# A change to a kernel

A Trainium2 kernel in Tile. Each change is traced through the code before it is run; then its result is given, and at the end why.

## The inputs

From the reference program:

~~~python
D_MODEL = 1024
BATCH = 1
SEQ = 256
DEPTH = 2
ATT_HEAD_DIM = 64
ATT_HEADS = D_MODEL // ATT_HEAD_DIM
ATT_WIDTH = ATT_HEADS * ATT_HEAD_DIM
ROT_DIM = ATT_HEAD_DIM // 4
ROPE_THETA = 500000.0
MOBA_BLOCK = 256
MOBA_TOPK = 3
MOBA_Q_CHUNK = 16
SSM_EXPAND = 2
D_INNER = SSM_EXPAND * D_MODEL
SSM_HEAD_DIM = 64
SSM_HEADS = D_INNER // SSM_HEAD_DIM
SSM_GROUPS = 8
SSM_STATE = 128
SSM_CONV = 4
SSM_CHUNK = 256
XBC_DIM = D_INNER + 2 * SSM_GROUPS * SSM_STATE
D_FF = 4 * D_MODEL
ALPHA = (2 * DEPTH) ** 0.25
BETA = (8 * DEPTH) ** -0.25
LN_EPS = 1e-5
RMS_EPS = 1e-5
IN_SPLITS = (ATT_WIDTH, ATT_WIDTH, ATT_WIDTH, D_INNER, XBC_DIM, SSM_HEADS, D_MODEL, D_MODEL)
IN_WIDTH = sum(IN_SPLITS)
kernel_name = 'moba_ssd_gated_hybrid_deepnorm'
_drawn_inputs = setup_inputs
def setup_inputs(seed: int = 0) -> dict:
    key = jax.random.key(seed)
    ks = jax.random.split(key, 20)
    f32 = jnp.float32
    def nrm(k, shape, scale):
        return jax.random.normal(k, shape, f32) * scale
    x = jax.random.normal(ks[0], (BATCH, SEQ, D_MODEL), f32)
    start = jax.random.randint(ks[1], (BATCH, 1), 0, 1024)
    positions = (start + jnp.arange(SEQ)[None, :]).astype(jnp.int32)
    ln1_g = 1.0 + nrm(ks[2], (DEPTH, D_MODEL), 0.02)
    ln1_b = nrm(ks[3], (DEPTH, D_MODEL), 0.02)
    w_in = nrm(ks[4], (DEPTH, D_MODEL, IN_WIDTH), D_MODEL ** -0.5)
    conv_w = nrm(ks[5], (DEPTH, SSM_CONV, XBC_DIM), SSM_CONV ** -0.5)
    conv_b = nrm(ks[6], (DEPTH, XBC_DIM), 0.01)
    u = jax.random.uniform(ks[7], (DEPTH, SSM_HEADS), f32)
    dt0 = jnp.exp(u * (math.log(0.1) - math.log(0.001)) + math.log(0.001))
    dt_bias = dt0 + jnp.log(-jnp.expm1(-dt0))
    a_log = jnp.log(jax.random.uniform(ks[8], (DEPTH, SSM_HEADS), f32, 1.0, 16.0))
    d_skip = 1.0 + nrm(ks[9], (DEPTH, SSM_HEADS), 0.1)
    ssm_norm_w = 1.0 + nrm(ks[10], (DEPTH, D_INNER), 0.02)
    w_attn_proj = nrm(ks[11], (DEPTH, ATT_WIDTH, D_MODEL), BETA * ATT_WIDTH ** -0.5)
    w_ssm_proj = nrm(ks[12], (DEPTH, D_INNER, D_MODEL), BETA * D_INNER ** -0.5)
    w_out = nrm(ks[13], (DEPTH, D_MODEL, D_MODEL), BETA * D_MODEL ** -0.5)
    ln2_g = 1.0 + nrm(ks[14], (DEPTH, D_MODEL), 0.02)
    ln2_b = nrm(ks[15], (DEPTH, D_MODEL), 0.02)
    w_up = nrm(ks[16], (DEPTH, D_MODEL, D_FF), D_MODEL ** -0.5)
    w_down = nrm(ks[17], (DEPTH, D_FF, D_MODEL), BETA * D_FF ** -0.5)
    return {'x': x, 'positions': positions, 'ln1_g': ln1_g, 'ln1_b': ln1_b, 'w_in': w_in,
            'conv_w': conv_w, 'conv_b': conv_b, 'dt_bias': dt_bias, 'a_log': a_log,
            'd_skip': d_skip, 'ssm_norm_w': ssm_norm_w, 'w_attn_proj': w_attn_proj,
            'w_ssm_proj': w_ssm_proj, 'w_out': w_out, 'ln2_g': ln2_g, 'ln2_b': ln2_b,
            'w_up': w_up, 'w_down': w_down}
def setup_inputs(seed=0):
    import zlib
    import numpy as np
    out = dict(_drawn_inputs(seed))
    spreads = {}
    factors = {'conv_b': 8.0, 'd_skip': 5.714, 'ssm_norm_w': 22.735, 'w_attn_proj': 3.102}
    for name, (base, spread) in spreads.items():
        noise = np.random.default_rng([zlib.crc32(name.encode()), seed]).standard_normal(out[name].shape)
        drawn = base * np.exp(spread * noise) if base else spread * noise
        out[name] = __import__('jax').numpy.asarray(drawn.astype(out[name].dtype))
    for name, factor in factors.items():
        out[name] = (out[name] * factor).astype(out[name].dtype)
    return out
~~~

## The kernel

This version passes the check below. Parts that the changes do not touch are left out, as marked.

~~~python
import math
from collections import defaultdict
from contextlib import ExitStack
import numpy as np
import concourse.bass as bass
import concourse.tile as tile
from concourse import mybir
from concourse._compat import with_exitstack
F32 = mybir.dt.float32
F32R = mybir.dt.float32r
I32 = mybir.dt.int32
AF = mybir.ActivationFunctionType
OP = mybir.AluOpType
D = 1024
S = 256
DEPTH = 2
ALPHA = float(np.float32((2 * DEPTH) ** 0.25))
EPS = 1e-5
NEG = -1.0e30
KD = D // 128
CHUNK = 512
NP = 32 * 5 + 16 + 16
HALVES = 185
HALF = 1024
KF = 32
SLOTS = 370
LATE = 79
U_BUFS = 31
Y_BUFS = 4
LOAD_AHEAD = 8
LOW_AHEAD = 4
START = -10
WARM = 10
SS0, SS_STRIDE = 72, 6.75
SS_AT = tuple(int(SS0 + SS_STRIDE * (2 * g + 1)) + 6 for g in range(8))
AT_S = (98, 111, 118, 125, 132, 138, 145, 152)
AT_V = (111, 125, 132, 138, 145, 152, 159, 165)
def _bcast_rows(ap, offset, n):
    return bass.AP(tensor=ap.tensor, offset=ap.offset + offset, ap=[[0, 128], [1, n]])
def _two_pi_pieces(n, bits):
    rest = 2.0 * math.pi
    out = []
    for _ in range(n):
        if rest == 0.0:
            break
        e = math.floor(math.log2(abs(rest)))
        q = 2.0 ** (e - bits + 1)
        p = round(rest / q) * q
        out.append(p)
        rest -= p
    return out
@with_exitstack
def trunk(ctx: ExitStack, tc: tile.TileContext, x, xT, pos, w, pch, hp, lnp, out):
    nc = tc.nc
    PSUM = bass.MemoryType.PSUM
    consts = ctx.enter_context(tc.tile_pool(name="consts", bufs=1))
    sb = ctx.enter_context(tc.tile_pool(name="sb", bufs=1))
    ps = ctx.enter_context(tc.tile_pool(name="ps", bufs=1, space=PSUM))
    dram = ctx.enter_context(tc.tile_pool(name="dram", bufs=1, space=bass.MemoryType.DRAM))
    ctx.enter_context(tc.manual_schedule())
    slots = {}
# ... lines 62 to 65 left out
    W = {}
    def at(s, fn, *a, **k):
        steps[int(s)].append(lambda: fn(*a, **k))
    busy = set()
    def res(s):
        s = int(s)
        while s in busy:
            s += 1
        busy.add(s)
        return s
    def u_tile(name, dt=F32, shape=(128, 2, CHUNK)):
        return sb.tile(list(shape), dt, name=name, tag="u", bufs=U_BUFS)
    def new_acc(name):
        return ps.tile([128, CHUNK], F32, name=name, tag="acc", bufs=4)
    def new_yav(name):
        return ps.tile([128, CHUNK], F32, name=name, tag="yav", bufs=2)
    def new_tmp(name):
        return ps.tile([128, CHUNK], F32, name=name, tag="tmp", bufs=2)
    raws = {}
    HALVED = ((0, 0), (0, 1), (0, 2))
    def pieces(key, only=None):
        if key not in HALVED:
            return (slice(0, HALF),)
        both = (slice(0, 512), slice(512, HALF))
        return both if only is None else both[only:only + 1]
    def load_half(key, only=None):
        L, h = key
        if key not in raws:
            raws[key] = u_tile(f"raw{L}_{h}", shape=(128, HALF))
        for c in (slice(0, HALF),) if only is None else pieces(key, only):
            nc.sync.dma_start(out=raws[key][:, c], in_=w[L * HALVES + h, :, c])
    def high_half(key, only=None):
        L, h = key
        if key not in W:
            W[key] = u_tile(f"whi{L}_{h}", F32R, (128, HALF))
        for c in pieces(key, only):
            nc.scalar.copy(out=W[key][:, c], in_=raws[key][:, c])
    def low_half(key):
        L, h = key
        lo = u_tile(f"wlo{L}_{h}", F32R, (128, HALF))
        raw = raws.pop(key)
        for c in pieces(key):
            nc.vector.tensor_tensor(out=lo[:, c], in0=raw[:, c], in1=W[key][:, c].bitcast(F32), op=OP.subtract)
        W[key] = (W[key], lo)
    def need(L, h, s, early=None):
        low = s - LOW_AHEAD if early is None else early
        lows[low].append((L, h))
        highs[low - 2].append((L, h))
        loads[low - 2 - LOAD_AHEAD].append((L, h))
    def mm3(o, xh, xl, wh, wl, first, last):
        nc.tensor.matmul(o, xh, wh, start=first, stop=False)
        nc.tensor.matmul(o, xh, wl, start=False, stop=False)
        nc.tensor.matmul(o, xl, wh, start=False, stop=last)
    def cols(base, L, h0, src, alloc, nk=KD, outer_from=None, quiet=False):
        g = {}
        outer_from = nk if outer_from is None else outer_from
        def slot(pairs):
            if "o" not in g:
                g["o"] = alloc()
            for low in range(2):
                for t, k in pairs:
                    wt, c = W[L, h0 + k // 2][low], (k % 2) * CHUNK
                    xh, xl, kk = src(k)
                    for j, x in enumerate((xh, xl)[:2 - low]):
                        nc.tensor.matmul(g["o"][t], x[:, kk, t * 128:t * 128 + 128], wt[:, c:c + CHUNK],
                                         start=(k == 0 and not low and not j), stop=(k == nk - 1 and low == 1))
        s = base
        for k in range(0, outer_from):
            if k % 2 == 0:
                need(L, h0 + k // 2, s)
            slots[s] = (slot, [(0, k), (1, k)])
            s += 1
        for t in range(2):
            for k in range(outer_from, nk, 2):
                if t == 0:
                    need(L, h0 + k // 2, s, base - 12 + k if quiet else None)
                slots[s] = (slot, [(t, k), (t, k + 1)])
                s += 1
        return g
    def acc_pair(name):
        def f():
            f.tile = [new_acc(name + "a"), new_acc(name + "b")]
            return f.tile
        return f
    def yav_pair(name):
        def f():
            f.tile = [new_yav(name + "a"), new_yav(name + "b")]
            return f.tile
        return f
    def rows(base, L, h0, k0, accs, src, outer=False):
        def one(t, n, k):
            wh, wl = W[L, h0 + k - k0]
            xh, xl, kk = src(k)
            mm3(accs()[n, t], xh[:, kk, t * 128:t * 128 + 128], xl[:, kk, t * 128:t * 128 + 128],
                wh[:, n * CHUNK:n * CHUNK + CHUNK], wl[:, n * CHUNK:n * CHUNK + CHUNK], k == 0, k == KF - 1)
        def slot(todo):
            for a in todo:
                one(*a)
# ... lines 164 to 177 left out
    ident = consts.tile([128, 128], F32, name="ident")
# ... lines 179 to 181 left out
    cmask = consts.tile([128, 384], F32, name="cmask")
    amask = consts.tile([128, 256], F32, name="amask")
    mhalf = consts.tile([128, 8], F32, name="mhalf")
    ones = consts.tile([128, 128], F32R, name="ones")
    def late_consts():
        nc.gpsimd.memset(cmask, 1.0)
        nc.gpsimd.memset(amask, 0.0)
        for c in (0, 256):
            nc.gpsimd.affine_select(out=cmask[:, c:c + 128], in_=cmask[:, c:c + 128], pattern=[[1, 128]],
                                    compare_op=OP.is_ge, fill=0.0, base=0, channel_multiplier=-1)
        nc.gpsimd.affine_select(out=amask[:, 128:256], in_=amask[:, 128:256], pattern=[[-1, 128]],
                                compare_op=OP.is_ge, fill=NEG, base=0, channel_multiplier=1)
        nc.gpsimd.memset(mhalf, -0.5)
        nc.vector.tensor_scalar(out=ones, in0=ident, scalar1=0.0, scalar2=1.0, op0=OP.mult, op1=OP.add)
# ... lines 196 to 199 left out
    x_tok = consts.tile([128, 2, D], F32, name="x_tok")
    def new_x(name):
        both = sb.tile([128, KD, 2, S], F32R, name=name, tag="xhl", bufs=1)
        return both[:, :, 0, :], both[:, :, 1, :], both
    X = {}
    X[0] = new_x("x0")
    xraw = {}
    def load_x(j):
        a, n = ((0, 1), (1, 1), (2, 2), (4, 2), (6, 2))[j]
        t = u_tile(f"xraw{j}", shape=(128, n, S))
        nc.sync.dma_start(out=t, in_=xT[:, a:a + n, :])
        xraw[a] = t
    def split_x(k, n):
        src = xraw[k]
        hi, lo = (X[0][i][:, k:k + n, :] for i in range(2))
        nc.scalar.copy(out=hi, in_=src)
        nc.vector.tensor_tensor(out=lo, in0=src, in1=hi.bitcast(F32), op=OP.subtract)
    def load_x_tok():
        nc.sync.dma_start(out=x_tok, in_=x.rearrange("(t p) d -> p t d", p=128))
    cos2 = consts.tile([128, 2, 16], F32, name="cos2")
    sin2 = consts.tile([128, 2, 16], F32, name="sin2")
    R = {}
    def rope_load():
        R["posi"] = consts.tile([128, 2], I32, name="posi")
        nc.gpsimd.dma_start(out=R["posi"], in_=pos)
        R["invf"] = consts.tile([128, 8], F32, name="invf")
        for j in range(8):
            nc.gpsimd.memset(R["invf"][:, j:j + 1], float(np.float32(500000.0 ** (-2.0 * j / 16.0))))
        for n in ("ang", "nrev"):
            R[n] = consts.tile([128, 2, 8], F32, name=n)
    def rope_angles():
        posf = consts.tile([128, 2], F32, name="posf")
        ang, nrev, MAGIC = R["ang"], R["nrev"], 12582912.0
        nc.vector.tensor_copy(posf, R["posi"])
        for t in range(2):
            nc.vector.tensor_scalar(out=ang[:, t, :], in0=R["invf"], scalar1=posf[:, t:t + 1], scalar2=None,
                                    op0=OP.mult)
        nc.vector.tensor_scalar(out=nrev, in0=ang, scalar1=1.0 / (2.0 * math.pi), scalar2=MAGIC,
                                op0=OP.mult, op1=OP.add)
        nc.vector.tensor_scalar(out=nrev, in0=nrev, scalar1=MAGIC, scalar2=None, op0=OP.subtract)
    def rope_reduce(a, b):
        ang, nrev = R["ang"], R["nrev"]
        for p in _two_pi_pieces(8, 6)[a:b]:
            nc.vector.scalar_tensor_tensor(out=ang, in0=nrev, scalar=-p, in1=ang, op0=OP.mult, op1=OP.add)
    def rope_sin():
        ang = R["ang"]
        nc.vector.tensor_scalar(out=ang, in0=ang, scalar1=3.1415925, scalar2=-3.1415925, op0=OP.min, op1=OP.max)
        nc.scalar.activation(sin2[:, :, 8:16], ang, AF.Sin)
    def rope_cos():
        ang, nrev = R["ang"], R["nrev"]
        nc.vector.tensor_scalar(out=sin2[:, :, 0:8], in0=sin2[:, :, 8:16], scalar1=-1.0, scalar2=None, op0=OP.mult)
        nc.vector.scalar_tensor_tensor(out=nrev, in0=ang, scalar=-1.0, in1=ang, op0=OP.mult, op1=OP.min)
        nc.vector.tensor_scalar(out=nrev, in0=nrev, scalar1=math.pi / 2, scalar2=None, op0=OP.add)
        for h in range(2):
            nc.scalar.activation(cos2[:, :, 8 * h:8 * h + 8], nrev, AF.Sin)
    def split_psum(s, hi, lo, src):
        nc.scalar.copy(out=hi, in_=src)
        if s is None:
            nc.vector.tensor_tensor(out=lo, in0=src, in1=hi.bitcast(F32), op=OP.subtract)
            return
        at(s, lambda: nc.vector.tensor_tensor(out=lo, in0=src, in1=hi.bitcast(F32), op=OP.subtract))
    def new_T(name):
        return (u_tile(name + "h", F32R, (128, 4, S)), u_tile(name + "l", F32R, (128, 4, S)))
    def transpose_half(s, dst, src, t, j, name):
        tp = new_tmp(name).rearrange("p (k s) -> p k s", k=4)
        for k in range(4):
            nc.tensor.transpose(tp[:, k, :], src[:, k * 128:k * 128 + 128], ident)
        split_psum(s, dst[0][:, j:j + 4, t * 128:t * 128 + 128], dst[1][:, j:j + 4, t * 128:t * 128 + 128], tp)
    def transpose_pair(src, c, name):
        tp = new_tmp(name).rearrange("p (k s) -> p k s", k=2)
        for k in range(2):
            for t in range(2):
                nc.tensor.transpose(tp[:, k, t * 128:t * 128 + 128],
                                    src[:, t, c + k * 128:c + k * 128 + 128], ident)
        return tp
    def rstd_of(dst, src, n):
        nc.gpsimd.tensor_tensor(out=dst, in0=src, in1=mhalf[:, 0:n], op=OP.pow)
    class Norm:
        def __init__(self, name, mix, gb, xn):
            self.name, self.mix, self.gb, self.xn = name, mix, gb, xn
            self.st, self.mv = {}, {}
        def part(self, t, n, bn=True):
            if n == 0:
                self.st[t] = sb.tile([128, 2, 6], F32, name=f"{self.name}st{t}", tag="st", bufs=3)
                self.mv[t] = sb.tile([128, 5], F32, name=f"{self.name}mv{t}", tag="mv", bufs=3)
            xs = x_tok[:, t, n * CHUNK:n * CHUNK + CHUNK]
            nc.vector.scalar_tensor_tensor(out=xs, in0=xs, scalar=ALPHA, in1=self.mix(n, t),
                                           op0=OP.mult, op1=OP.add)
            if bn:
                self.bn(t, n)
        def bn(self, t, n):
            nc.vector.bn_stats(out=self.st[t][:, n, :], in_=x_tok[:, t, n * CHUNK:n * CHUNK + CHUNK])
        def stats(self, t):
            mv = self.mv[t]
            nc.vector.bn_aggr(out=mv[:, 0:2], in_=self.st[t])
            nc.vector.tensor_scalar(out=mv[:, 2:3], in0=mv[:, 1:2], scalar1=EPS, scalar2=None, op0=OP.add)
            rstd_of(mv[:, 3:4], mv[:, 2:3], 1)
        def scale(self, t, ns=(0, 1)):
            mv, gb = self.mv[t], self.gb()
            for n in ns:
                xs = x_tok[:, t, n * CHUNK:n * CHUNK + CHUNK]
                nc.vector.scalar_tensor_tensor(out=xs, in0=xs, scalar=mv[:, 0:1], in1=gb[n][:, 0, :],
                                               op0=OP.subtract, op1=OP.mult)
                nc.vector.scalar_tensor_tensor(out=xs, in0=xs, scalar=mv[:, 3:4], in1=gb[n][:, 1, :],
                                               op0=OP.mult, op1=OP.add)
        def scale_aside(self, t, n):
            mv, gb = self.mv[t], self.gb()
            xs = x_tok[:, t, n * CHUNK:n * CHUNK + CHUNK]
            nc.vector.scalar_tensor_tensor(out=mv[:, 4:5], in0=mv[:, 0:1], scalar=-1.0, in1=mv[:, 3:4],
                                           op0=OP.mult, op1=OP.mult)
            nc.scalar.activation(xs, xs, AF.Identity, scale=mv[:, 3:4], bias=mv[:, 4:5])
            nc.gpsimd.tensor_tensor(out=xs, in0=xs, in1=gb[n][:, 0, :], op=OP.mult)
            nc.gpsimd.tensor_tensor(out=xs, in0=xs, in1=gb[n][:, 1, :], op=OP.add)
            nc.sync.dma_start(out=out[t * 128:t * 128 + 128, n * CHUNK:n * CHUNK + CHUNK], in_=xs)
        def centre(self, t, n):
            xs = x_tok[:, t, n * CHUNK:n * CHUNK + CHUNK]
            nc.vector.scalar_tensor_tensor(out=xs, in0=xs, scalar=self.mv[t][:, 0:1], in1=self.gb()[n][:, 0, :],
                                           op0=OP.subtract, op1=OP.mult)
        def last(self, t, n, eng):
            xs = x_tok[:, t, n * CHUNK:n * CHUNK + CHUNK]
            nc.vector.scalar_tensor_tensor(out=xs, in0=xs, scalar=self.mv[t][:, 3:4], in1=self.gb()[n][:, 1, :],
                                           op0=OP.mult, op1=OP.add)
            eng.dma_start(out=out[t * 128:t * 128 + 128, n * CHUNK:n * CHUNK + CHUNK], in_=xs)
        def turn(self, t, n):
            transpose_half(None, X[self.xn], x_tok[:, t, n * CHUNK:n * CHUNK + CHUNK], t, 4 * n,
                           f"{self.name}x{t}{n}")
    def load_ln(dst, L, which):
        for n in range(2):
            g = u_tile(f"ln{L}{which}{n}")
            for j in range(2):
                nc.gpsimd.dma_start(out=g[:, j, :], in_=_bcast_rows(
                    lnp, ((L * 2 + which) * 2 + j) * D + n * CHUNK, CHUNK))
            dst.append(g)
    def plan_layer(L):
        B = L * SLOTS
        P = {}
        def load_params():
            P["pc"] = sb.tile([128, NP], F32, name=f"pc{L}", tag="pc", bufs=2)
            nc.gpsimd.dma_start(out=P["pc"], in_=pch[L])
            P["hp"] = sb.tile([128, 2, 32], F32, name=f"hpt{L}", tag="hpt", bufs=2)
            nc.gpsimd.dma_start(out=P["hp"], in_=bass.AP(tensor=hp.tensor, offset=hp.offset + L * 64,
                                                         ap=[[0, 128], [32, 2], [1, 32]]))
        at(B - 40 if L else 1, load_params)
        busy.update(B + v + i for v in AT_S for i in range(2))
        xsrc = lambda k: (X[2 * L][0], X[2 * L][1], k)
        def gemm_ct(o, h, half):
            wh, wl = W[L, h]
            for i in range(4):
                k, c = 4 * half + i, (4 * half + i) * 128
                xh, xl, kk = xsrc(k)
                a, b = wh[:, c:c + 128], wl[:, c:c + 128]
                nc.tensor.matmul(o, a, xh[:, kk, :], start=(k == 0), stop=False)
                nc.tensor.matmul(o, a, xl[:, kk, :], start=False, stop=False)
                nc.tensor.matmul(o, b, xh[:, kk, :], start=False, stop=(k == KD - 1))
        def gemm_ct2(o, h, half, src, k0=None, nh=1):
            wh, wl = W[L, h]
            k0 = 4 * half if k0 is None else k0
            end = k0 + 4 == 8 * nh
            def both():
                for i in range(4):
                    x2, kk = src(k0 + i)
                    nc.tensor.matmul(o, wh[:, (4 * half + i) * 128:(4 * half + i) * 128 + 128],
                                     x2[:, kk].rearrange("p j s -> p (j s)"), start=(k0 + i == 0),
                                     stop=(end and i == 3))
            def left():
                for i in range(4):
                    x2, kk = src(k0 + i)
                    nc.tensor.matmul(o[:, 0:S], wl[:, (4 * half + i) * 128:(4 * half + i) * 128 + 128],
                                     x2[:, kk, 0, :], start=False, stop=False)
            for f in (left, both) if k0 % 8 == 4 else (both, left):
                f()
        def take_right(out, o):
            nc.scalar.copy(out=out, in_=o[:, S:2 * S])
        def add_left(out, o):
            nc.vector.tensor_tensor(out=out, in0=o[:, 0:S], in1=out, op=OP.add)
        def dt_slot(half):
            if half == 0:
                P["dtp"] = new_acc(f"dtp{L}")
            gemm_ct(P["dtp"][:, 0:S], 4, half)
        def dt_evac():
            P["dtc"] = sb.tile([32, S], F32, name=f"dtc{L}", tag="csT", bufs=2)
            nc.scalar.copy(out=P["dtc"], in_=P["dtp"][0:32, 0:S])
        def dt_tok():
            dtp = new_tmp(f"dtt{L}")
            for t in range(2):
                nc.tensor.transpose(dtp[:, t * 32:t * 32 + 32], P["dtc"][:, t * 128:t * 128 + 128],
                                    ident[0:32, 0:32])
            P["dtp"] = dtp
        def dt_softplus():
            hpt, dtp = P["hp"], P["dtp"]
            aneg = sb.tile([128, 32], F32, name=f"aneg{L}", tag="aneg", bufs=1)
            dt = sb.tile([128, 2, 32], F32, name=f"dt{L}", tag="dt", bufs=2)
            dw = sb.tile([128, 4, 64], F32, name=f"dw{L}", tag="dw", bufs=1)
# ... lines 393 to 411 left out
            adt = sb.tile([128, 2, 32], F32, name=f"adt{L}", tag="adt", bufs=1)
            P["adt"] = adt
            nc.vector.tensor_tensor(out=adt, in0=dt, in1=aneg.unsqueeze(1).to_broadcast([128, 2, 32]), op=OP.mult)
        def dt_sums():
            adt = P["adt"]
            csp = new_tmp(f"csp{L}")
            nc.tensor.matmul(csp[0:32, 0:256], adt[:, 0, :], cmask[:, 0:256], start=True, stop=False)
            nc.tensor.matmul(csp[0:32, 128:256], adt[:, 1, :], cmask[:, 0:128], start=False, stop=True)
            csT = sb.tile([32, S], F32, name=f"csT{L}", tag="csT", bufs=2)
            nc.scalar.copy(out=csT, in_=csp[0:32, 0:256])
            P["csT"] = csT
            P["csd"] = dram.tile([32, S], F32, name=f"csd{L}", tag="csd", bufs=2)
            nc.sync.dma_start(out=P["csd"], in_=csT)
        def dt_turn():
            ctp = new_tmp(f"ctp{L}")
            for t in range(2):
                nc.tensor.transpose(ctp[:, t * 32:t * 32 + 32], P["csT"][:, t * 128:t * 128 + 128],
                                    ident[0:32, 0:32])
            cst = sb.tile([128, 2, 32], F32, name=f"cst{L}", tag="cst", bufs=2)
            nc.vector.tensor_copy(cst.rearrange("p t h -> p (t h)"), ctp[:, 0:64])
            P["cst"] = cst
        need(L, 4, B + 8)
        for half in range(2):
            slots[B + 8 + half] = (dt_slot, half)
        at(B + 10, dt_evac)
        at(B + 12, dt_tok)
        at(B + 12, dt_softplus)
        at(B + 17, dt_sums)
        at(B + 27, dt_turn)
        busy.update(B + i for i in (12, 17, 27))
        XB = B + 10
        cacc, c4s = {}, {}
        def conv_slot(i, half):
            if half == 0:
                cacc[i] = new_acc(f"acc_x{L}_{i}")
            gemm_ct(cacc[i][:, 0:S], 5 + i, half)
        def conv_taps(i, first):
            if i % 4 == 0 and first:
                c4s[i // 4] = u_tile(f"cv{L}_{i // 4}", shape=(128, 4, S))
            pc, c, o = P["pc"], c4s[i // 4][:, i % 4, :], cacc[i][:, 0:S]
            q = i * 5
            if first:
                nc.scalar.activation(c, o, AF.Identity, scale=pc[:, q + 3:q + 4], bias=pc[:, q + 4:q + 5])
                return
            for j in range(3):
                d = 3 - j
                nc.vector.scalar_tensor_tensor(out=c[:, d:S], in0=o[:, 0:S - d], scalar=pc[:, q + j:q + j + 1],
                                               in1=c[:, d:S], op0=OP.mult, op1=OP.add)
        def conv_silu(b):
            nc.scalar.activation(c4s[b], c4s[b], AF.Silu)
        xs_t, cbm = {}, {}
        def xs_turn(b, t):
            if t == 0:
                xs_t[b] = u_tile(f"xs{L}{b}")
            tp = new_tmp(f"xtp{L}{b}{t}")
            for i in range(4):
                nc.tensor.transpose(tp[:, i * 128:i * 128 + 128], c4s[b][:, i, t * 128:t * 128 + 128], ident)
            nc.scalar.copy(out=xs_t[b][:, t, :], in_=tp)
        def xs_dt(b, t):
            x = xs_t[b][:, t, :].rearrange("p (h d) -> p h d", h=8)
            nc.gpsimd.tensor_tensor(out=x, in0=x, in1=P["dt"][:, t, 8 * b:8 * b + 8].unsqueeze(2).to_broadcast(
                [128, 8, 64]), op=OP.mult)
        def cb_make(g):
            c4 = c4s[4 + g // 2]
            bt, ct = c4[:, 2 * (g % 2), :], c4[:, 2 * (g % 2) + 1, :]
            cp = new_tmp(f"cbp{L}{g}")
            nc.tensor.matmul(cp[:, 0:256], bt[:, 0:128], ct, start=True, stop=True)
            nc.tensor.matmul(cp[:, 256:384], bt[:, 128:256], ct[:, 128:256], start=True, stop=True)
            cbm[g] = sb.tile([128, 384], F32, name=f"cb{L}{g}", tag="cb", bufs=8)
            nc.vector.tensor_tensor(out=cbm[g], in0=cp[:, 0:384], in1=cmask, op=OP.mult)
        for i in range(32):
            need(L, 5 + i, XB + 2 * i)
            for half in range(2):
                slots[XB + 2 * i + half] = (conv_slot, i, half)
            at(XB + 2 * i + 2, conv_taps, i, True)
            at(XB + 2 * i + 3, conv_taps, i, False)
        for b in range(8):
            r = XB + 8 * b + 8
            at(r + 2, conv_silu, b)
            for j in range(2):
                if b < 4:
                    e = res(r + 7 + j)
                    at(e, xs_turn, b, j)
                    at(e, xs_dt, b, j)
                else:
                    at(res(r + 5 + j), cb_make, 2 * (b - 4) + j)
        T = {}
        def qk_evac(which, c, f):
            tk = T[which + "s", c] = u_tile(f"{which}s{L}{c}")
            for t in range(2):
                nc.scalar.copy(out=tk[:, t, :], in_=f.tile[t])
        def qk_rope(which, c):
            tk = T[which + "s", c]
            rt = sb.tile([128, 2, 8, 16], F32, name=f"{which}r{L}{c}", tag="rope", bufs=1)
            t4 = tk.rearrange("p t (h d) -> p t h d", h=8)
            for o in range(2):
                nc.vector.tensor_tensor(
                    out=rt[:, :, :, 8 * o:8 * o + 8], in0=t4[:, :, :, 8 - 8 * o:16 - 8 * o],
                    in1=sin2[:, :, 8 * o:8 * o + 8].unsqueeze(2).to_broadcast([128, 2, 8, 8]), op=OP.mult)
            a = t4[:, :, :, 0:16]
            nc.vector.tensor_tensor(out=a, in0=a, in1=cos2.unsqueeze(2).to_broadcast([128, 2, 8, 16]), op=OP.mult)
            nc.vector.tensor_tensor(out=a, in0=a, in1=rt, op=OP.add)
        def qk_turn(which, c, j):
            if j == 0:
                T[which, c] = u_tile(f"{which}T{L}{c}", shape=(128, 4, S))
            tp = transpose_pair(T[which + "s", c], 256 * j, f"{which}tp{L}{c}{j}")
            eng = nc.scalar.copy if j == 0 else nc.vector.tensor_copy
            eng(out=T[which, c][:, 2 * j:2 * j + 2, :], in_=tp)
        def v_evac(c, f):
            T["v", c] = u_tile(f"v{L}{c}")
            for t in range(2):
                nc.scalar.copy(out=T["v", c][:, t, :], in_=f.tile[t])
        for c in range(2):
            for i, which in enumerate("qkv"):
# ... lines 526 to 528 left out
                cols(base, L, 37 + 4 * (j - 1) if j else 0, xsrc, f,
                     outer_from=0 if (j == 0 and L) else None, quiet=True)
                if which == "v":
                    at(base + 8, v_evac, c, f)
                else:
                    late = LATE if (j == 0 and not L) else 0
                    at(base + 9, qk_evac, which, c, f)
                    at(base + 9 + late, qk_rope, which, c)
                    at(res(base + 12 + late), qk_turn, which, c, 0)
                    at(res(base + 13 + late), qk_turn, which, c, 1)
        zs, ga, gs = {}, {}, {}
        zb = {}
        def z_slot(i, half):
            if half == 0:
                zb[i] = new_acc(f"acc_z{L}_{i}")
            gemm_ct2(zb[i], 57 + i, half, lambda k: (X[2 * L][2], k))
        def z_right(i):
            if i % 4 == 0:
                zs[i // 4] = u_tile(f"z{L}{i // 4}", shape=(128, 4, S))
            take_right(zs[i // 4][:, i % 4, :], zb[i])
        def z_left(i):
            add_left(zs[i // 4][:, i % 4, :], zb.pop(i))
        def z_silu(b):
            nc.scalar.activation(zs[b], zs[b], AF.Silu)
        for i in range(16):
            base = B + 114 + 2 * i
            need(L, 57 + i, base)
            for half in range(2):
                slots[base + half] = (z_slot, i, half)
            at(base + 2, z_right, i)
            at(base + 3, z_left, i)
            if i % 4 == 3:
                at(base + 4, z_silu, i // 4)
        def gate_evac(d, n, f, name):
            d[n] = u_tile(f"{name}{L}{n}")
            for t in range(2):
                nc.scalar.activation(d[n][:, t, :], f.tile[t], AF.Sigmoid)
        for d, name, base, h0 in ((ga, "ga", B + 146, 73), (gs, "gs", B + 162, 81)):
            for n in range(2):
                f = acc_pair(f"acc_{name}{L}{n}")
                cols(base + 8 * n, L, h0 + 4 * n, xsrc, f)
                at(base + 8 * n + 8, gate_evac, d, n, f, name)
        G = {}
        attT = {}
        def at_scores(p):
            sp = [new_tmp(f"sp{L}_{2 * p + i}") for i in range(2)]
            c, kk = p // 4, p % 4
            for a, b in ((0, 128), (128, 384)):
                for i in range(2):
                    qh, kh = T["q", c][64 * i:64 * i + 64, kk, :], T["k", c][64 * i:64 * i + 64, kk, :]
                    nc.tensor.matmul(sp[i][:, a:b], qh[:, a:a + 128], kh[:, 0:b - a], start=True, stop=True)
            for i in range(2):
                at_mask(2 * p + i, sp[i])
        def at_mask(h, sp):
            e = sb.tile([128, 384], F32, name=f"pe{L}_{h}", tag="e15", bufs=4)
            nm = sb.tile([128, 6], F32, name=f"nm{L}_{h}", tag="nm", bufs=3)
            for t, (a, b) in enumerate(((0, 128), (128, 384))):
                nc.vector.tensor_tensor_reduce(out=e[:, a:b], in0=sp[:, a:b], in1=amask[:, 256 + a - b:256], scale=-0.125,
                                               scalar=3.0e38, op0=OP.add, op1=OP.min, accum_out=nm[:, t:t + 1])
            G["e", h], G["nm", h] = e, nm
        def at_exp(h):
            e, nm = G["e", h], G["nm", h]
            for t, (a, b) in enumerate(((0, 128), (128, 384))):
                nc.scalar.activation(e[:, a:b], e[:, a:b], AF.Exp, scale=-1.0, bias=nm[:, t:t + 1],
                                     accum_out=nm[:, 2 + t:3 + t])
        def at_norm(h):
            e, nm = G["e", h], G.pop(("nm", h))
            nc.vector.reciprocal(out=nm[:, 4:6], in_=nm[:, 2:4])
            for t, (a, b) in enumerate(((0, 128), (128, 384))):
                nc.vector.tensor_scalar(out=e[:, a:b], in0=e[:, a:b], scalar1=nm[:, 4 + t:5 + t], scalar2=None,
                                        op0=OP.mult)
        def at_turn(h):
            e = G.pop(("e", h))
            tp = new_tmp(f"pt{L}_{h}")
            for i in range(3):
                nc.tensor.transpose(tp[:, i * 128:i * 128 + 128], e[:, i * 128:i * 128 + 128], ident)
            pt = sb.tile([128, 384], F32, name=f"pts{L}_{h}", tag="pt", bufs=2)
            nc.scalar.copy(out=pt, in_=tp[:, 0:384])
            G["pt", h] = pt
# ... lines 608 to 620 left out
        def at_out(s, g):
            if g % 2 == 0:
                attT[g // 2] = new_T(f"attT{L}{g // 2}")
            r = slice(2 * (g % 2), 2 * (g % 2) + 2)
            split_psum(s, attT[g // 2][0][:, r, :], attT[g // 2][1][:, r, :], G.pop(("av", g)))
        def at_pair(p):
            s = B + AT_S[p]
            at(s, at_scores, p)
            for i in range(2):
                at(s + 1 + i, at_exp, 2 * p + i)
                at(s + 2 + i, at_norm, 2 * p + i)
            v = B + AT_V[p]
            r = v - 5
            for i in range(2):
                r = res(r)
                at(r, at_turn, 2 * p + i)
                r += 1
            assert r < v
            at(v, at_av, p)
            if p % 2 == 1:
                at(v + 1, at_out, v + 1, p // 2)
        E = {}
        yT = {}
        def ss_load(p):
            E["pb", p] = sb.tile([128, 2, S], F32, name=f"pb{L}_{p}", tag="pb", bufs=2)
            nc.sync.dma_start(out=E["pb", p].rearrange("p i s -> p (i s)"),
                              in_=P["csd"][2 * p:2 * p + 2, :].rearrange("h s -> (h s)").partition_broadcast(128))
        def ss_seg(p):
            pb = E.pop(("pb", p))
            e = sb.tile([128, 2, 384], F32, name=f"ev{L}_{p}", tag="e3", bufs=3)
            cst = P["cst"]
            for i in range(2):
                h = 2 * p + i
                for t in range(2):
                    nc.vector.tensor_scalar(out=e[:, i, 256 * t:256 + 128 * t], in0=pb[:, i, 128 * t:256],
                                            scalar1=cst[:, t, h:h + 1], scalar2=0.0,
                                            op0=OP.subtract, op1=OP.min)
            E[p] = e
        def ss_exp(p):
            nc.scalar.activation(E[p], E[p], AF.Exp)
        def ss_mask(p):
            e = E[p]
            nc.vector.tensor_tensor(out=e, in0=e, in1=cbm[p // 2].unsqueeze(1).to_broadcast([128, 2, 384]),
                                    op=OP.mult)
        def ss_y(p):
            g = p // 2
            if p % 2 == 0:
                E["yp", g] = new_yav(f"yp{L}{g}").rearrange("p (k s) -> p k s", k=2)
            yp, e, xt = E["yp", g][:, p % 2, :], E.pop(p), xs_t[p // 4]
            for t in range(2):
                for i in range(2):
                    hs = slice((2 * (p % 4) + i) * 64, (2 * (p % 4) + i) * 64 + 64)
                    nc.tensor.matmul(yp[64 * i:64 * i + 64, 128 * t:256], xt[:, t, hs],
                                     e[:, i, 256 * t:256 + 128 * t], start=(t == 0), stop=(t == 1))
        def ss_sum(g):
            y = sb.tile([128, 2, S], F32, name=f"y{L}{g}", tag="y", bufs=Y_BUFS)
            yp = E.pop(("yp", g))
            for k in range(2):
                ct = 2 * g + k
                nc.vector.scalar_tensor_tensor(out=y[:, k, :], in0=c4s[ct // 4][:, ct % 4, :],
                                               scalar=P["pc"][:, 176 + ct:177 + ct], in1=yp[:, k, :],
                                               op0=OP.mult, op1=OP.add)
            E["y", g] = y
        def ss_gate(g):
            y = E["y", g]
            k = 2 * (g % 2)
            nc.vector.tensor_tensor(out=y, in0=y, in1=zs[g // 2][:, k:k + 2, :], op=OP.mult)
        def ss_square(g):
            E["sq", g] = sb.tile([128, 2, S], F32, name=f"sq{L}{g}", tag="sq", bufs=1)
            nc.scalar.activation(E["sq", g], E["y", g], AF.Square)
        def ss_add(g):
            sq = E["sq", g]
            nc.vector.tensor_tensor(out=sq[:, 0, :], in0=sq[:, 0, :], in1=sq[:, 1, :], op=OP.add)
        def ss_sq_high(g):
            E["sh", g] = sb.tile([128, 2, S], F32R, name=f"sh{L}{g}", tag="sh", bufs=1)
            nc.scalar.copy(out=E["sh", g][:, 0, :], in_=E["sq", g][:, 0, :])
        def ss_sq_low(g):
            sh = E["sh", g]
            nc.vector.tensor_tensor(out=sh[:, 1, :], in0=E.pop(("sq", g))[:, 0, :], in1=sh[:, 0, :].bitcast(F32),
                                    op=OP.subtract)
        def ss_mean(g):
            tp = new_tmp(f"sqp{L}{g}")
            sh = E.pop(("sh", g))
            for j in range(2):
                nc.tensor.matmul(tp[:, 0:S], ones, sh[:, j, :], start=(j == 0), stop=(j == 1))
            r = sb.tile([128, S], F32, name=f"rs{L}{g}", tag="rs", bufs=1)
            rc = sb.tile([128, 8], F32, name=f"rc{L}{g}", tag="rc", bufs=2)
            nc.vector.transpose(r, tp[:, 0:S])
            nc.vector.tensor_scalar(out=rc, in0=r.rearrange("p (b r) -> p b r", b=8)[:, :, 0],
                                    scalar1=1.0 / 256.0, scalar2=EPS, op0=OP.mult, op1=OP.add)
            rstd_of(rc, rc, 8)
            E["rs", g], E["rc", g] = r, rc
        def ss_rstd(g):
            nc.vector.transpose(E["rs", g].rearrange("p (b r) -> p b r", b=8),
                                E.pop(("rc", g)).unsqueeze(2).to_broadcast([128, 8, 32]))
        def ss_scale(g):
            y, r = E["y", g], E.pop(("rs", g))
            for k in range(2):
                ct = 2 * g + k
                nc.vector.scalar_tensor_tensor(out=y[:, k, :], in0=y[:, k, :],
                                               scalar=P["pc"][:, 160 + ct:161 + ct], in1=r,
                                               op0=OP.mult, op1=OP.mult)
        def ss_high(g):
            if g % 2 == 0:
                yT[g // 2] = new_T(f"yT{L}{g // 2}")
            k = 2 * (g % 2)
            nc.scalar.copy(out=yT[g // 2][0][:, k:k + 2, :], in_=E["y", g])
        def ss_low(g):
            k = 2 * (g % 2)
            hi, lo = (a[:, k:k + 2, :] for a in yT[g // 2])
            nc.vector.tensor_tensor(out=lo, in0=E.pop(("y", g)), in1=hi.bitcast(F32), op=OP.subtract)
        free = 0
        for g in range(8):
            v = B + SS_AT[g]
            for p in (2 * g, 2 * g + 1):
                s = int(B + SS0 + SS_STRIDE * p)
                at(s - 10, ss_load, p)
                at(s - 1, ss_seg, p)
                at(s + 2, ss_exp, p)
                at(s + 3, ss_mask, p)
                at(v, ss_y, p)
            at(v + 1, ss_sum, g)
            s = free = max(v + 2, B + 114 + 8 * (g // 2) + 12, free + 7)
            for i, step in ((-1, ss_gate), (1, ss_square), (2, ss_add), (3, ss_sq_high), (5, ss_sq_low)):
                at(s + i, step, g)
            s = res(s + 8)
            at(s, ss_mean, g)
            at(s + 2, ss_rstd, g)
            at(s + 2, ss_scale, g)
            at(s + 3, ss_high, g)
            at(s + 5, ss_low, g)
        for p in range(8):
            at_pair(p)
        mT, mb = {}, {}
        gb1, gb2 = [], []
        def ap_gate(n, f):
            for t in range(2):
                a = ga[n][:, t, :]
                nc.vector.tensor_tensor(out=a, in0=f.tile[t], in1=a, op=OP.mult)
        def merge(n, t, f):
            m = gs[n][:, t, :]
            nc.vector.tensor_tensor(out=m, in0=f.tile[t], in1=m, op=OP.mult)
            nc.vector.tensor_tensor(out=m, in0=m, in1=ga[n][:, t, :], op=OP.add)
        def merge_turn(n, t):
            if t == 0:
                mT[n] = new_T(f"mT{L}{n}")
            transpose_half(None, mT[n], gs[n][:, t, :], t, 0, f"mTt{L}{n}{t}")
        for n in range(2):
            f = acc_pair(f"acc_ap{L}{n}")
            cols(B + 178 + 8 * n, L, 89 + 4 * n, lambda k: (*attT[k // 4], k % 4), f)
            at(B + 178 + 8 * n + 8, ap_gate, n, f)
        for n in range(2):
# ... lines 773 to 788 left out
        def new_x_at(i):
            X[i] = new_x(f"x{i}")
# ... lines 791 to 803 left out
        M = B + 242
        hT, hr = {}, {}
        msrc = lambda k: (X[2 * L + 1][0], X[2 * L + 1][1], k)
        def up_relu(c, t, o):
            if t == 0:
                hr[c] = u_tile(f"rl{L}{c}")
            nc.scalar.activation(hr[c][:, t, :], o, AF.Relu)
        def up_square(c, t):
            r = hr[c][:, t, :]
            nc.vector.tensor_tensor(out=r, in0=r, in1=r, op=OP.mult)
        def up_turn(s, t):
            if t == 0:
                hT[0] = new_T(f"hT{L}0")
            transpose_half(s, hT[0], hr[0][:, t, :], t, 0, f"hTt{L}{t}")
# ... lines 818 to 823 left out
        ub = {}
        def up_slot(c, i, half):
            if half == 0:
                ub[c, i] = (new_tmp if i % 2 else new_yav)(f"up{L}{c}{i}")
            gemm_ct2(ub[c, i], 125 + 8 * (c - 1) + i, half, lambda k: (X[2 * L + 1][2], k))
        def up_part(c, i):
            return hr[c][:, i // 2, (i % 2) * S:(i % 2) * S + S]
        def up_right(c, i):
            if i == 0:
                hr[c] = u_tile(f"rl{L}{c}")
            take_right(up_part(c, i), ub[c, i])
        def up_left(c, i):
            add_left(up_part(c, i), ub.pop((c, i)))
        def up_relu_square(c, j):
            r = hr[c][:, j, :]
            nc.vector.scalar_tensor_tensor(out=r, in0=r, scalar=0.0, in1=r, op0=OP.max, op1=OP.mult)
        def up_high(c, j):
            if j == 0:
                hT[c] = new_T(f"hT{L}{c}")
            nc.scalar.copy(out=hT[c][0][:, 2 * j:2 * j + 2, :], in_=hr[c][:, j, :].rearrange("p (k s) -> p k s", k=2))
        def up_low(c, j):
            nc.vector.tensor_tensor(out=hT[c][1][:, 2 * j:2 * j + 2, :],
                                    in0=hr[c][:, j, :].rearrange("p (k s) -> p k s", k=2),
                                    in1=hT[c][0][:, 2 * j:2 * j + 2, :].bitcast(F32), op=OP.subtract)
# ... lines 848 to 862 left out
        def dacc():
            if not D2:
                for n in range(2):
                    for t in range(2):
                        D2[n, t] = new_acc(f"acc_d{L}{n}{t}")
            return D2
# ... lines 869 to 880 left out
        if last:
# ... lines 882 to 889 left out
            for n in range(2):
                at(e + 4, nm2.last, 1, n, (nc.sync, nc.scalar)[n])
            return
        at(e, nm2.scale, 0)
        at(e + 2, nm2.part, 1, 0, False)
        at(e + 3, nm2.turn, 0, 0)
        at(e + 3, nm2.bn, 1, 0)
        at(e + 4, nm2.part, 1, 1)
        at(e + 4, nm2.turn, 0, 1)
        at(e + 4, nm2.stats, 1)
        at(e + 4, nm2.scale, 1)
        at(e + 7, nm2.turn, 1, 0)
        at(e + 8, nm2.turn, 1, 1)
        busy.update(e + i for i in (3, 4, 7, 8))
    at(3, late_consts)
    at(2, rope_load)
    at(74, rope_angles)
    at(76, rope_reduce, 0, 4)
    at(77, rope_reduce, 4, 8)
    at(78, rope_sin)
    at(79, rope_cos)
    at(150, load_x_tok)
    for L in range(DEPTH):
        plan_layer(L)
    def pull(d, first):
        for s in sorted(s for s in d if s < first):
            d[first] += d.pop(s)
        d[first].sort()
    for d, first in ((loads, START + 1), (highs, -3), (lows, -3)):
        pull(d, first)
# ... lines 920 to 942 left out
        for key in highs.get(s, ()):
            high_half(key)
        for key in lows.get(s, ()):
# ... lines 946 to 948 left out
        for key in loads.get(s, ()):
# ... lines 950 to 953 left out
def _cols(m, c0, n):
    kb = m.shape[0] // 256
    a = m[:, c0:c0 + n * CHUNK].reshape(kb, 2, 128, n, CHUNK)
    return a.transpose(3, 0, 2, 1, 4).reshape(n * kb, 128, HALF)
def _rows(m):
    return m.reshape(-1, 128, D)
def _tiles(m, starts):
    out = [m[:, a:a + 128].reshape(-1, KD, 128, 128).transpose(0, 2, 1, 3).reshape(-1, 128, HALF) for a in starts]
    return np.concatenate(out)
def _layout(inputs):
    f = {k: np.asarray(v) for k, v in inputs.items()}
    halves, pch, hp, lnp = [], [], [], []
    X = 5120
# ... lines 967 to 969 left out
    for L in range(DEPTH):
# ... lines 971 to 1005 left out
def kernel(**inputs):
# ... lines 1007 to 1010 left out
    for name, a in _layout(inputs).items():
        a = np.ascontiguousarray(a)
        arrays[f"in_{name}_dram"] = a
        args.append(nc.dram_tensor(f"in_{name}_dram", a.shape, mybir.dt.from_np(a.dtype), kind="ExternalInput").ap())
    args.append(nc.dram_tensor("out_0_dram", (S, D), F32, kind="ExternalOutput").ap())
# ... lines 1016 to 1020 left out
~~~

## The check

Each version is built for the chip and then run in the instruction-level simulator with its race detector on. The run must end, and the outputs must be finite and agree with the reference within bounds. A version can fail by a data race, a semaphore race, a deadlock, NaN or inf, wrong values, a read of memory that it has not written, or a refusal by the build. The simulator fills memory that was never written with NaN and refuses most reads of bytes that still belong to an earlier tile. Tile gives a tile its slot at its first write; tiles of one tag take their slots in the order in which the code first writes them, while other ready work may be reordered; a deadlock over slots is found when the kernel is built.

## Change 1, to the kernel above

~~~diff
--- before.py
+++ after.py
@@ -634,7 +634,7 @@
             for i in range(2):
                 r = res(r)
                 at(r, at_turn, 2 * p + i)
-                r += 1
+                r += 1 + p // 7
             assert r < v
             at(v, at_av, p)
             if p % 2 == 1:
@@ -743,7 +743,7 @@
             s = free = max(v + 2, B + 114 + 8 * (g // 2) + 12, free + 7)
             for i, step in ((-1, ss_gate), (1, ss_square), (2, ss_add), (3, ss_sq_high), (5, ss_sq_low)):
                 at(s + i, step, g)
-            s = res(s + 8)
+            s = res(s + 9)
             at(s, ss_mean, g)
             at(s + 2, ss_rstd, g)
             at(s + 2, ss_scale, g)
~~~

### Trace

1. Hunk 1, `at_pair`: `r += 1 + p // 7` adds 2 instead of 1 for p = 7 only. It touches the step of the second `at_turn`, the `busy` set, the `assert r < v`, and tags "tmp", "pt", "e15". Hunk 2, `ss` loop: `res(s + 9)` replaces `res(s + 8)`. It moves `ss_mean`, `ss_rstd`, `ss_scale`, `ss_high` and `ss_low` of each group one step later, and touches `busy` and tags "sh", "rs", "rc", "y", "tmp" and the `yT` halves.

2. Steps of the ss loop, relative to B. `SS_AT` = int(72 + 6.75(2g+1)) + 6 gives 84, 98, 111, 125, 138, 152, 165, 179. `s = free = max(v + 2, B + 114 + 8 * (g // 2) + 12, free + 7)` gives 126, 133, 140, 147, 154, 161, 168, 181 (for B = 0; with L = 1 the same offsets). Reserved by `AT_S` are 98-99, 111-112, 118-119, 125-126, 132-133, 138-139, 145-146, 152-153. So `res(s + 9)` gives 135, 142, 149, 156, 163, 170, 177, 190; none is in the `AT_S` reservations. Before the change it gave 134, 141, 148, 155, 162, 169, 176, 189.

3. Does hunk 1 trip `assert r < v`? `at_pair` runs after the ss loop, so the new reservations count. p = 0: r = 106, 107, v = 111. p = 3: v = 138, r starts at 133, busy; 134 is now free; then 135 is busy, so 136; r = 137 < 138. p = 4: 140, 141. p = 5: 147, 148. p = 6: 154, 155. p = 7: v = 165, first 160, r = 162, which hunk 2 has freed (163 is taken instead); r ends at 164 < 165. The assert holds.

4. Do the moved turns break "e15" (bufs=4) or "pt" (bufs=2)? Pair p + 2 writes "e15" at `AT_S[p+2]`: p = 3 turns at 134 and 136, pair 5 scores at 138; p = 5 turns at 147 and 148, pair 7 scores at 152. For "pt", `at_av` of pair 6 is at 159 and pair 7 turns at 160 and 162, before `at_av` at 165. The body of `at_av` is left out, but its step is printed. These orders hold.

5. "sh", bufs=1: first written by `ss_sq_high` at s + 3, last read by `ss_mean`, now at s + 9. The next group writes at s + 7 + 3 = s + 10. Group 0: read at 135, next write at 136. Group 5: 170 against 171. One step remains. "sq" does not move. "rs", bufs=1: written at m, last read by `ss_scale` at m + 2, next written at m + 7. Both hold.

6. "y", `bufs=Y_BUFS` = 4: `y = sb.tile(... tag="y", bufs=Y_BUFS)` is first written by `ss_sum` at v + 1, and the last read is `ss_low`, `in0=E.pop(("y", g))`, at m + 5. Group 4 takes the slot of group 0.
   - Group 4's first write: 138 + 1 = 139.
   - Group 0's last read before the change: 134 + 5 = 139. Both sat in `steps[139]`, and `at` appends group 0 in an earlier loop trip, so the read came first.
   - Group 0's last read now: 135 + 5 = 140.
   Groups 5 and 6: y5 at 153 against 147; y6 at 166 against 154; y7 at 180 against 161. Only group 4 against 0 is crossed, in both layers.

7. Can something else free the slot by 139? The five live tiles at that point are y0 to y4 in four slots. y1, y2 and y3 are read to 147, 154 and 161, so none is released sooner. `ss_sum(4)` is a VectorE instruction that needs the release of y0; that release needs `ss_low(0)`, also `nc.vector`, emitted one step later. The code enters `tc.manual_schedule()`, so the written order is the planned one. The Trainium skill's PSUM page gives the VectorE queue as strict FIFO, so the later `ss_low(0)` cannot pass the blocked `ss_sum(4)`.

8. Remaining place: `ss_low(7)` is now at 195, and the reader of `yT` is in left-out lines, so nothing follows from it. The new `tmp` order has each tile read by evacuations in its own step, where printed.

9. Hunk 1 closes by the arithmetic of step 3. Hunk 2 uses up the whole margin of "y": group 4's first write precedes group 0's last read on the same in-order engine, a cycle over a slot that the build should find. It would be escaped only if the scheduler moved `ss_low(0)` ahead, which manual scheduling speaks against. The forecast is a deadlock.

Verdict before the run: it deadlocks (chance of passing: 7 in 100).

### Result

The version deadlocked.

~~~text
DeadlockException: Deadlock detected!
Tile y04_2751 (needed by I-2752, InstTensorScalarPtr from kernel.py::680) is waiting for a slot of tag 'y' of pool 'sb' (bufs=4); all of that tag's slots are held by y00_1735, y01_1951, y02_2170, y03_2444.
Tile sqp01_2822 (needed by I-2823, InstMatmult from kernel.py::705) is waiting for a slot of tag 'tmp' of pool 'ps' (bufs=2); all of that tag's slots are held by pt0_8_2774, pt0_9_2800.
If the tiles on a line above must be live at the same time, raise bufs= for their tag or give some of them another tag.
  line 1016, in kernel: with tile.TileContext(nc) as tc:
~~~

## Trying a fix

Step 6 found this fault: y04_2751 is first written at 139, while y00_1735, whose slot it needs, is read until 140. The wait for sqp01_2822, at 142, shows what piles up behind. A repair must end the tail at its former steps without moving `ss_mean` back.

~~~diff
--- before.py
+++ after.py
@@ -748,6 +748,6 @@
             at(s + 2, ss_rstd, g)
             at(s + 2, ss_scale, g)
-            at(s + 3, ss_high, g)
-            at(s + 5, ss_low, g)
+            at(s + 2, ss_high, g)
+            at(s + 4, ss_low, g)
         for p in range(8):
             at_pair(p)
~~~

`ss_low(0)` returns to step 139, appended ahead of `ss_sum(4)`, so "y" is released in time with `Y_BUFS` at 4. `ss_high` returns to 137, after `ss_scale` in that step, so the `yT` tiles keep their former place among the "u" tiles, and `ss_low(7)` ends at 194 again. No space is added. The risk left is the one-step "sh" margin and the new order of "tmp" tiles, both ordered correctly in the printed lines. Chance of passing: 90 in 100.

The patched version passed the check.

The pass confirms that the "y" slot comes free in time. The patched version was not run on a chip. The patch cures the fault without a fifth buffer: `ss_mean`, `ss_rstd` and `ss_scale` keep their delay, while `ss_high` and `ss_low` give theirs up. Moving `ss_high` was not tested alone.

"A repair must end the tail at its former steps" is too strong: by the printed steps `at(s + 4, ss_low, g)` alone restores the "y" order, and the message itself names a larger `bufs=` as another way. Neither was run.

That the `sqp01` wait "shows what piles up behind" is likely, but the message does not name the link. That the new "tmp" order is correct "in the printed lines" also leans on the left-out `at_av`.

## Why change 1 failed

The deciding rule comes from the code and the message: when all of a tag's slots are held, the next tile gets one only after the last use of a tile that holds one, here `ss_low(0)` for y0, and under `tc.manual_schedule()` the build did not move `ss_low(0)` ahead of `ss_sum(4)` on their common queue. Before the change both sat in one step, and only the order in which `at` appended them, group 0 in an earlier loop trip, protected the slot.

On a chip. The build stops while the instructions are being ordered, so no program exists and nothing reaches a chip.

The trace in hindsight. The forecast was right. Step 6 decided it, and step 7 closed the escape by the in-order VectorE queue. The result settles step 9's doubt whether the scheduler might move `ss_low(0)` ahead; it did not. Step 3's bound held, since the build passed the assert. The trace did not foresee the message's `tmp` line. Steps 3 and 4 lean partly on left-out lines, the `cols` bases and `at_av`. The trace named no second fault, and the patched version showed none.

To carry over. When a change delays the last reader of a rotating tile, compare its place in the written order with the first write of the tile `bufs` places later. If that write now comes first, all the other slots of the tag are held and none is released sooner, and the reader must wait behind the write, as on one in-order engine under a manual schedule, the slot never comes free. Where the two share a step, their append order decides.
